# A change to a kernel

A Trainium2 kernel in Tile. Each change is traced through the code before it is run; then its result is given, and at the end why.

## The inputs

From the reference program:

~~~python
D_MODEL = 2048
BATCH = 1
SEQ = 256
DEPTH = 2
HEAD_DIM = 64
MIX_WIDTH = D_MODEL
RW_WIDTH = MIX_WIDTH // 2
AT_WIDTH = MIX_WIDTH - RW_WIDTH
RW_HEADS = RW_WIDTH // HEAD_DIM
AT_HEADS = AT_WIDTH // HEAD_DIM
GQA_GROUP = 4
AT_KV_HEADS = AT_HEADS // GQA_GROUP
KV_WIDTH = AT_KV_HEADS * HEAD_DIM
DECAY_RANK = max(32, int(round(1.8 * D_MODEL ** 0.5 / 32)) * 32)
ICLR_RANK = DECAY_RANK
WINDOW = 128
BLOCK = 128
ROPE_THETA = 10000.0
NORM_EPS = 1e-6
LNX_EPS = 64e-5
RW_SHIFT_WIDTH = 3 * RW_WIDTH + DECAY_RANK + ICLR_RANK
IN_COLS = RW_SHIFT_WIDTH + RW_WIDTH + AT_WIDTH + 2 * KV_WIDTH + AT_WIDTH
kernel_name = "hybrid_rwkv7_swa_sink_encoder"
_drawn_inputs = setup_inputs
def setup_inputs(seed: int = 0) -> dict:
    key = jax.random.key(seed)
    ks = jax.random.split(key, 18)
    f32 = jnp.float32
    nrm = lambda k, shape, s: jax.random.normal(k, shape, f32) * s
    x = nrm(ks[0], (BATCH, SEQ, D_MODEL), 1.0)
    positions = (jnp.arange(SEQ, dtype=jnp.int32)[None, :]
                 + jax.random.randint(ks[1], (BATCH, 1), 0, 1024, dtype=jnp.int32))
    norm_g = 1.0 + nrm(ks[2], (DEPTH, D_MODEL), 0.02)
    w_in = nrm(ks[3], (DEPTH, D_MODEL, IN_COLS), D_MODEL ** -0.5)
    shift_mu = jax.random.uniform(ks[4], (DEPTH, 2, RW_SHIFT_WIDTH), f32, 0.0, 0.5)
    profile = jnp.tile(-6.5 + 5.0 * jnp.linspace(0.0, 1.0, HEAD_DIM, dtype=f32) ** 0.85, RW_HEADS)
    w0 = profile + nrm(ks[5], (DEPTH, 2, RW_WIDTH), 0.1)
    decay_up = nrm(ks[6], (DEPTH, 2, DECAY_RANK, RW_WIDTH), 0.5 * DECAY_RANK ** -0.5)
    a0 = nrm(ks[7], (DEPTH, 2, RW_WIDTH), 0.1)
    iclr_up = nrm(ks[8], (DEPTH, 2, ICLR_RANK, RW_WIDTH), 0.5 * ICLR_RANK ** -0.5)
    k_k = 0.85 + nrm(ks[9], (DEPTH, RW_WIDTH), 0.02)
    k_a = 1.0 + nrm(ks[10], (DEPTH, RW_WIDTH), 0.02)
    r_k = nrm(ks[11], (DEPTH, RW_HEADS, HEAD_DIM), 0.1)
    lnx_g = 1.0 + nrm(ks[12], (DEPTH, RW_WIDTH), 0.02)
    lnx_b = nrm(ks[13], (DEPTH, RW_WIDTH), 0.02)
    sink = nrm(ks[14], (DEPTH, AT_HEADS), 0.5)
    w_out = nrm(ks[15], (DEPTH, MIX_WIDTH, D_MODEL), MIX_WIDTH ** -0.5)
    final_g = 1.0 + nrm(ks[16], (D_MODEL,), 0.02)
    return {"x": x, "positions": positions, "norm_g": norm_g, "w_in": w_in, "shift_mu": shift_mu,
            "w0": w0, "decay_up": decay_up, "a0": a0, "iclr_up": iclr_up, "k_k": k_k, "k_a": k_a,
            "r_k": r_k, "lnx_g": lnx_g, "lnx_b": lnx_b, "sink": sink, "w_out": w_out,
            "final_g": final_g}
def setup_inputs(seed=0):
    import zlib
    import numpy as np
    out = dict(_drawn_inputs(seed))
    spreads = {}
    factors = {'decay_up': 4.253,
     'k_k': 5.065,
     'k_a': 4.067,
     'lnx_g': 4.904,
     'lnx_b': 4.629,
     'sink': 8.0,
     'final_g': 2.905}
    for name, (base, spread) in spreads.items():
        noise = np.random.default_rng([zlib.crc32(name.encode()), seed]).standard_normal(out[name].shape)
        drawn = base * np.exp(spread * noise) if base else spread * noise
        out[name] = jnp.asarray(drawn.astype(out[name].dtype))
    for name, factor in factors.items():
        out[name] = (out[name] * factor).astype(out[name].dtype)
    return out
~~~

## The kernel

This version passes the check below. Parts that the changes do not touch are left out, as marked.

~~~python
from contextlib import ExitStack
import numpy as np
import concourse.bass as bass
import concourse.tile as tile
from concourse import mybir
from concourse._compat import with_exitstack
F32 = mybir.dt.float32
F32R = mybir.dt.float32r
F16 = mybir.dt.float16
BF16 = mybir.dt.bfloat16
U8 = mybir.dt.uint8
I32 = mybir.dt.int32
AF = mybir.ActivationFunctionType
ALU = mybir.AluOpType
AX = mybir.AxisListType
PSUM = bass.MemoryType.PSUM
D = 2048
T = 256
DEPTH = 2
RW = 1024
NKT = D // 128
NP = 8
RANK = 96
NORM_EPS = 1e-6
LNX_EPS = 64e-5
CHUNK = 64
NC = T // CHUNK
DECAY_C = -0.5 * float(np.exp(-0.5))
NEG = -1e30
P_NG, P_MU0, P_MU1, P_KK, P_KA, P_RK, P_LG, P_LB, P_A0 = 0, 16, 42, 68, 76, 84, 92, 100, 108
P_N = 124
NSH = 26
QG0 = 2 + 4 * 8 + 2
SLOTS = 12
STAGE_P = (([5], [3, 4, 5, 6, 7, 8, 9, 10, 11]), ([2], [0, 2]))
STAGE_P0 = (([], [10, 11]), ([2], [2, 4, 5, 7, 8, 9, 10, 11]))
STAGE_I = (list(range(SLOTS)), [0, 1])
STAGE_B = (list(range(1, 12)), [0, 1, 2, 3, 4, 5])
ATT = [
    [3, 9],
    [1, 3, 5, 7, 9, 11],
    [0, 2, 4, 6, 7, 9, 10, 11],
]
ROT = {0: [2, 3], 1: [], 7: [3, 6, 9], 8: [1, 4], 9: []}
PRIO_B = 95
PRIO_LO = 40
PRIO_TC = 400
PREFETCH = 2
WARM = 11
def _layout():
    names = ["ident", "ones", "cen", "gmf", "gmb"]
    off = {n: 128 * i for i, n in enumerate(names)}
    n = 128 * len(names)
    off["inv"] = n
    off["sgn"] = n + 1
    n += 2
    off["band"] = n
    n += 512
    off["lvl"] = n
    n += 64 * len(LEVELS)
    off["eye"] = n
    return off, n + 64
MAGIC = 12582912.0
PI_IN = 3.1415925
def split_const(v, bits, n):
    parts = []
    rest = float(v)
    for i in range(n):
        q = 2.0 ** (int(np.floor(np.log2(abs(rest)))) - bits + 1)
        p = np.round(rest / q) * q if i < n - 1 else float(np.float32(rest))
        parts.append(float(p))
        rest -= p
    return parts
LEVELS = [1, 2, 4, 8, 16, 32]
C_OFF, C_N = _layout()
C_KEEP = C_OFF["band"]
def make_consts():
    c = np.zeros((128, C_N), np.float32)
    r = np.arange(128)
    blk = (r[:, None] // 64 == r[None, :] // 64).astype(np.float32)
    put = lambda n, v: c.__setitem__((slice(None), slice(C_OFF[n], C_OFF[n] + v.shape[1])), v)
    put("ident", np.eye(128, dtype=np.float32))
    put("ones", np.ones((128, 128), np.float32))
    put("cen", np.eye(128, dtype=np.float32) - blk / 64.0)
    jj, tt = (r % 64)[:, None], np.arange(64)[None, :]
    put("gmf", np.concatenate([jj < tt, jj <= tt], 1).astype(np.float32))
    put("gmb", np.concatenate([jj > tt, jj >= tt], 1).astype(np.float32))
    band = np.zeros((128, 2, 256), np.float32)
    i, k = r[:, None], r[None, :]
    band[:, 0, 128:] = np.where(k <= i, 0.0, NEG)
    band[:, 1, :128] = np.where(k >= i, 0.0, NEG)
    put("band", band.reshape(128, 512))
    import jax.numpy as jnp
    inv = np.asarray(jnp.power(10000.0, -jnp.arange(32, dtype=jnp.float32) / 32))
    c[:, C_OFF["inv"]] = inv[r % 32]
    c[:, C_OFF["sgn"]] = np.where(r % 64 < 32, -1.0, 1.0)
    m = np.zeros((128, len(LEVELS), 2, 32), np.float32)
    row = r % 64
    cols = np.arange(64)
    for li, b in enumerate(LEVELS):
        lo = cols[(cols // b) % 2 == 0]
        up = cols[(cols // b) % 2 == 1]
        m[:, li, 0] = row[:, None] // b == lo[None, :] // b + 1
        m[:, li, 1] = row[:, None] // b == up[None, :] // b - 1
    put("lvl", m.reshape(128, -1))
    put("eye", (row[:, None] == cols[None, :]).astype(np.float32))
    return c
@with_exitstack
def hybrid_trunk_kernel(ctx, tc, xT, wi, wv, wo, par, fing, dup, iup, sink, pos, cst, out):
    nc = tc.nc
    V, A, G, PE, SY = nc.vector, nc.scalar, nc.gpsimd, nc.tensor, nc.sync
    def pool(name, bufs, **kw):
        return ctx.enter_context(tc.tile_pool(name=name, bufs=bufs, **kw))
    ctx.enter_context(tc.manual_schedule(engines={mybir.EngineType.PE}))
    cp = pool("cp", 1)
    wrp = pool("wrp", 3)
    wsp = pool("wsp", 2)
    sp = pool("sp", 1)
    big = pool("big", 4)
    dram = pool("dram", 1, space=bass.MemoryType.DRAM)
    ps_main = pool("ps_main", 2, space=PSUM)
    ps_c = pool("ps_c", 1, space=PSUM)
    ps_w = pool("ps_w", 2, space=PSUM)
    def wpair(name):
        return ps_w.tile([128, 2, 512], F32, tag="w", name=name)
    def wbank(name):
        return wpair(name)[:, 0]
    def st(tag, shape, dt=F32, bufs=1):
        return sp.tile([128, *shape], dt, tag=tag, name=tag, bufs=bufs)
    def pick(t, rows, off, *dims):
        a = t[rows]
        return bass.AP(tensor=a.tensor, offset=a.offset + off, ap=[a.ap[0], *dims])
    every = slice(0, 128)
    half = (slice(0, 64), slice(64, 128))
    NL = len(LEVELS)
    PR = cp.tile([128, DEPTH, P_N], F32, name="PR")
    C = cp.tile([128, C_KEEP], F32, name="C")
    cc = lambda n, w=128: C[:, C_OFF[n] : C_OFF[n] + w]
    ident, ones, cen = (cc(n) for n in ("ident", "ones", "cen"))
    gm = (cc("gmf"), cc("gmb"))
    def bigt(dt, name):
        return big.tile([128, NKT, T], dt, tag="big", name=name)
    def x_split(XH, XL, x, k, l):
        g = G0[:, k : k + 1] if l == 0 else PR[:, l, P_NG + k : P_NG + k + 1]
        A.activation(XH[:, k, :], x, AF.Copy, scale=g)
        V.scalar_tensor_tensor(XL[:, k, :], x, g, XH[:, k, :].bitcast(F32), op0=ALU.mult, op1=ALU.subtract)
    class Norm:
        def add(self, sums):
            self.ps = wpair("pr")
            pr = self.ps[:, :, 0:1]
            self.rt = rt = st("rt", [2])
            self.dg = st("dg", [2, 128])
            for i, a in enumerate(sums):
                for b in range(2):
                    PE.matmul(pr[:, b], a[:, b * 128 : (b + 1) * 128], ones[:, 0:1], start=(i == 0), stop=(i == len(sums) - 1))
            with tc.high_priority(offset=100):
                V.tensor_scalar(rt, pr[:, :, 0], 1.0 / D, NORM_EPS, op0=ALU.mult, op1=ALU.add)
                G.tensor_tensor(rt, rt, mhalf[:, 0:2], op=ALU.pow)
                for b in range(2):
                    V.tensor_scalar(self.dg[:, b, :], ident, rt[:, b : b + 1], None, op0=ALU.mult)
        def spread(self):
            pb = self.pb = self.ps[:, 0, T : 2 * T]
            for b in range(2):
                PE.matmul(pb[:, b * 128 : (b + 1) * 128], ones, self.dg[:, b, :], start=True, stop=True)
            self.rb = st("rb", [T])
            A.activation(self.rb, pb, AF.Copy)
    def wload(src):
        raw = wrp.tile([128, 1024], F32, tag="raw", name="raw")
        SY.dma_start(out=raw, in_=src)
        return raw
    def wsplit(raw):
        hi = wsp.tile([128, 1024], F32R, tag="hi", name="hi")
        lo = wsp.tile([128, 1024], F32R, tag="lo", name="lo")
        for i in range(2):
            q = slice(i * 512, (i + 1) * 512)
            A.activation(hi[:, q], raw[:, q], AF.Copy)
            with tc.high_priority(offset=PRIO_LO):
                V.tensor_tensor(lo[:, q], raw[:, q], hi[:, q].bitcast(F32), op=ALU.subtract)
        return hi, lo
    def halves(src, raws=None):
        return [lambda i=i: wsplit(raws[i] if raws else wload(src[i])) for i in range(2)]
    class InTurn:
        def __init__(self, engine):
            self.engine = engine
        def __getattr__(self, name):
            return lambda *a, **k: tc.keep_in_program_order(getattr(self.engine, name)(*a, **k))
    PA, PV = InTurn(A), InTurn(V)
    class Stream:
        def __init__(self):
            self.q = []
            self.ready = []
            self.timers = []
        def add(self, load, steps, done=None):
            self.q.append((load, steps, done))
        def later(self, n, fn):
            self.timers.append([n, fn])
# ... lines 197 to 215 left out
    S = Stream()
    def gemm(src, operands, evac, raws=None, begin=None, bank=None):
        box = []
        def step(kk):
            def f(w):
                if not box:
                    box.append(bank() if bank else ps_main.tile([128, T], F32, tag="m", name="pm"))
                    if begin:
                        begin()
                pm = box[0]
                rh, rl = operands()
                k = kk % 8
                wh, wl = w[0][:, k * 128 : (k + 1) * 128], w[1][:, k * 128 : (k + 1) * 128]
                PE.matmul(pm, wh, rh[:, kk, :], start=(kk == 0), stop=False)
                PE.matmul(pm, wh, rl[:, kk, :], start=False, stop=False)
                PE.matmul(pm, wl, rh[:, kk, :], start=False, stop=(kk == 15))
            return f
        ld = halves(src, raws)
        S.add(ld[0], [step(k) for k in range(8)])
        S.add(ld[1], [step(k) for k in range(8, 16)], lambda: evac(box[0]))
    first_w = [wrp.tile([128, 1024], F32, tag="raw", name="raw") for _ in range(2)]
    G0 = cp.tile([128, NKT], F32, name="G0")
# ... lines 238 to 246 left out
    mhalf = cp.tile([128, 4], F32, name="mhalf")
    V.memset(mhalf, -0.5)
    DP = cp.tile([128, DEPTH, NSH + 8 + 8 + 16], F32, name="DP")
    LV = cp.tile([128, NL, 2, 128], U8, name="LV")
    AB, AL, QF = (cp.tile([128, 2, NC, 64], F16, name=n) for n in ("AB", "AL", "QF"))
    MSK = cp.tile([128, NC, 64], F16, name="MSK")
    EYE, NEYE, EYE2 = (cp.tile([128, 64], F16, name=n) for n in ("EYE", "NEYE", "EYE2"))
    band = cp.tile([128, 512], BF16, name="band")
    BONES = cp.tile([128, 128], F32R, name="BONES")
    FG = cp.tile([128, NKT], F32, name="FG")
    SK = cp.tile([128, DEPTH * 16], F32, name="SK")
    COS = cp.tile([128, T], F32, name="COS")
    SIN = cp.tile([128, T], F32, name="SIN")
    def setup():
# ... lines 261 to 274 left out
        V.tensor_scalar(SK, SK, 8.0, None, op0=ALU.mult)
# ... lines 276 to 282 left out
        V.tensor_copy(band, cin[:, 0:512])
        A.activation(BONES, ones, AF.Copy, scale=0.0)
        for r in half:
            A.activation(BONES[r, r], ones[r, r], AF.Copy)
        V.tensor_copy(EYE, cin[:, 512 + 64 * NL : 576 + 64 * NL])
        V.tensor_scalar(NEYE, EYE, -1.0, None, op0=ALU.mult)
        V.tensor_scalar(EYE2, EYE, 2.0, None, op0=ALU.mult)
        yield
        AN = st("VA", [2, T])
# ... lines 292 to 295 left out
        yield
        def reduce_by(dst, src, period, bits, shift):
            PV.tensor_scalar(nn, src, 1.0 / period, shift, op0=ALU.mult, op1=ALU.add)
            yield
            PV.tensor_scalar(nn, nn, MAGIC, MAGIC, op0=ALU.add, op1=ALU.subtract)
            yield
            cur = src
            for p in split_const(period, bits, 4):
                PV.scalar_tensor_tensor(dst, nn, -p, cur, op0=ALU.mult, op1=ALU.add)
                cur = dst
                yield
        two_pi = 2.0 * np.pi
        yield from reduce_by(ang, ang, two_pi * 4096.0, 7, 0.0)
        for dst, shift, add in ((SIN, 0.0, 0.0), (COS, 0.25, np.pi / 2)):
            yield from reduce_by(dst, ang, two_pi, 11, shift)
            if add:
                PV.tensor_scalar(dst, dst, float(add), None, op0=ALU.add)
            PV.tensor_scalar(dst, dst, PI_IN, -PI_IN, op0=ALU.min, op1=ALU.max)
            yield
        for dst in (SIN, COS):
            PA.activation(dst, dst, AF.Sin)
        yield
        PV.tensor_scalar(SIN, SIN, C[:, C_OFF["sgn"] : C_OFF["sgn"] + 1], None, op0=ALU.mult)
        yield
    def window(n, *gens, groups=SLOTS):
        done = 0
        for i in range(groups):
            for g, at in gens:
                for _ in range(at.count(i)):
                    if g.__name__ == "scan_b":
                        with tc.high_priority(offset=PRIO_B):
                            next(g, None)
                    else:
                        next(g, None)
            upto = n * (i + 1) // groups
# ... lines 331 to 335 left out
    for l in range(DEPTH):
        L = Layer()
        L.xin = layers[-1].xd if layers else xT
        if l + 1 < DEPTH:
            L.xd = dram.tile([128, NKT, T], F32, tag=f"xd{l}", name=f"xd{l}")
        layers.append(L)
    end = Layer()
    def queue_inputs(l):
        L = layers[l]
        prm = lambda o, j: PR[:, l, o + j : o + j + 1]
        dpm = lambda o, j: DP[:, l, o + j : o + j + 1]
        def inproj(ct, evac, **kw):
            gemm(wi[l, ct], lambda: (L.XH, L.XL), evac, **kw)
        def shift_evac(j, place):
            def evac(pm):
                dst = place()
                u = st("u", [T], bufs=2)
                V.tensor_tensor(u, pm, L.norm.rb, op=ALU.mult)
                A.activation(dst, u, AF.Identity, scale=dpm(0, j))
                V.scalar_tensor_tensor(dst[:, 1:T], u[:, 0 : T - 1], prm(P_MU0, j), dst[:, 1:T], op0=ALU.mult, op1=ALU.add)
                V.scalar_tensor_tensor(dst[:, 0 : T - 1], u[:, 1:T], prm(P_MU1, j), dst[:, 0 : T - 1], op0=ALU.mult, op1=ALU.add)
            return evac
        def silu_evac(place):
            def evac(pm):
                g = st("g", [T], bufs=2)
                th = st("g", [T], bufs=2)
                V.tensor_tensor(g, pm, L.norm.rb, op=ALU.mult)
                A.activation(th, g, AF.Tanh, scale=0.5)
                V.scalar_tensor_tensor(place(), th, 1.0, g, op0=ALU.add, op1=ALU.mult)
            return evac
        def new(t, name, tag, bufs):
            def place():
                t[name] = st(tag, [T], bufs=bufs)
                return t[name]
            return place
        def xw_evac(pm):
            t = {}
            shift_evac(24, new(t, "xw", "kr", 4))(pm)
            xw = t["xw"]
            A.activation(xw[0:RANK, :], xw[0:RANK, :], AF.Tanh)
            V.memset(xw[RANK : RANK + 1, :], 1.0)
            L.TW = (st("TW", [T], F32R), st("acc", [T], F32R))
            split(L.TW, xw, RANK + 1)
        def xa_evac(pm):
            t = {}
            shift_evac(25, new(t, "xa", "kr", 4))(pm)
            L.XA = (st("XA", [T], F32R), st("rrot", [T], F32R))
            split(L.XA, t["xa"], RANK)
        def split(hl, x, rows):
            hi, lo = (a[0:rows] for a in hl)
            A.activation(hi, x[0:rows], AF.Copy)
            V.tensor_tensor(lo, x[0:rows], hi.bitcast(F32), op=ALU.subtract)
        if l == 0:
            inproj(0, lambda pm: S.later(29, lambda: xw_evac(pm)), raws=first_w, bank=lambda: wbank("pm")[:, 0:T])
            inproj(1, lambda pm: S.later(13, lambda: xa_evac(pm)))
        else:
            inproj(0, xw_evac)
            inproj(1, xa_evac)
        L.ts = [dict() for _ in range(NP)]
        def ups(p, t):
            def begin():
                for n, src, rows in (("iu", iup, RANK), ("du", dup, RANK + 1)):
                    t[n] = st("g", [2, 128], bufs=2)
                    SY.dma_start(out=t[n][0:rows], in_=src[l, :, :, p * 128 : (p + 1) * 128].rearrange("d r c -> r d c"))
            return begin
        def value_evac(p, t):
            ev = shift_evac(8 + p, new(t, "v", "vg", 8))
            def parts():
                for n, rows in (("iu", RANK), ("du", RANK + 1)):
                    raw = t[n]
                    t[n] = (st(n + "h", [2, 128], F32R), st(n, [2, 128], F32R))
                    hi, lo = (a[0:rows] for a in t[n])
                    PA.activation(hi, raw[0:rows], AF.Copy)
                    PV.tensor_tensor(lo, raw[0:rows], hi.bitcast(F32), op=ALU.subtract)
            def evac(pm):
                ev(pm)
                S.later(6, parts)
# ... lines 413 to 419 left out
        def rope_evac(place):
            def evac(pm):
# ... lines 422 to 425 left out
                CR, SR = rope
                raw = st("u", [T], bufs=2)
                rot = st("rrot", [T])
                A.activation(raw, pm, AF.Copy)
                for q in range(4):
                    SY.dma_start(out=rot[q * 32 : q * 32 + 32, :], in_=raw[(q ^ 1) * 32 : (q ^ 1) * 32 + 32, :])
                hi, lo = place()
                def turn():
                    PV.tensor_tensor(raw, raw, CR, op=ALU.mult)
                    PV.tensor_tensor(rot, rot, SR, op=ALU.mult)
                    PV.tensor_tensor(raw, raw, rot, op=ALU.add)
                def parts():
                    PA.activation(hi, raw, AF.Copy)
                    PV.tensor_tensor(lo, raw, hi.bitcast(F32), op=ALU.subtract)
                S.later(13, turn)
                S.later(15, parts)
            return evac
        pvs = []
        def v_step(kk, b):
            def f(w):
                if not pvs:
                    pvs.extend(ps_main.tile([128, T], F32, tag="m", name="pva") for _ in range(2))
                k = kk % 4
                wh, wl = (x[:, k * 256 : (k + 1) * 256] for x in w)
                tb = slice(b * 128, (b + 1) * 128)
                PE.matmul(pvs[b], L.XH[:, kk, tb], wh, start=(kk == 0), stop=False)
                PE.matmul(pvs[b], L.XH[:, kk, tb], wl, start=False, stop=False)
                PE.matmul(pvs[b], L.XL[:, kk, tb], wh, start=False, stop=(kk == 15))
            return f
        def v_evac():
            L.VA = st("VA", [2, 256])
            with tc.high_priority(offset=PRIO_B):
                A.activation(L.VA[:, 0, :], pvs[0], AF.Copy, scale=L.norm.rt[:, 0:1])
                V.tensor_scalar(L.VA[:, 1, :], pvs[1], L.norm.rt[:, 1:2], None, op0=ALU.mult)
        for qt in range(4):
            S.add(
                lambda qt=qt: wsplit(wload(wv[l, qt])),
                [v_step(qt * 4 + k, b) for k in range(4) for b in range(2)],
                v_evac if qt == 3 else None,
            )
        def k_place(m):
            def place():
                if m == 0:
                    L.KA = [st("KA", [2, T], F32R), [st(n, [T], F32R) for n in ("kd", "kkr")]]
                return L.KA[0][:, m, :], L.KA[1][m]
            return place
# ... lines 472 to 474 left out
        def q_place(j):
            def place():
                hi = st("kr", [T], F32R, bufs=4)
                lo = st(("iu", "du", "iuh", "duh")[j % 4], [T], F32R)
                L.tq[j]["q"] = (hi, lo)
                return hi, lo
            return place
        for n in ("q0", "q1", "q2", "q3", "g0", "q4", "g1", "q5", "g2", "q6", "g3", "q7", "g4", "g5", "g6", "g7"):
            j = int(n[1])
            if n[0] == "q":
                inproj(QG0 + 2 * j, rope_evac(q_place(j)))
            else:
                inproj(QG0 + 2 * j + 1, silu_evac(new(L.tq[j], "g", "vg", 8)))
    def queue_output(l):
        L = layers[l]
        last = l + 1 == DEPTH
        def tile_of(k):
            xs = []
            def begin():
                xs.append(st("vg", [T], bufs=8))
                SY.dma_start(out=xs[0], in_=L.xin[:, k, :])
            def evac(pm):
                if last and k == 0:
                    L.X2 = bigt(F32, "X2")
                x = L.X2[:, k, :] if last else xs[0]
                V.tensor_tensor(x, pm, xs[0], op=ALU.add)
                to = end if last else layers[l + 1]
                if k == 0:
                    to.norm = Norm()
                    to.acc = st("acc", [T])
                    if not last:
                        to.XH, to.XL = bigt(F32R, "XH"), bigt(F32R, "XL")
                if not last:
                    x_split(to.XH, to.XL, x, k, l + 1)
                    SY.dma_start(out=L.xd[:, k, :], in_=x)
                if k == 0:
                    A.activation(to.acc, x, AF.Square)
                else:
                    sq = st("mf", [T])
                    A.activation(sq, x, AF.Square)
                    if k < NKT - 1:
                        V.tensor_tensor(to.acc, to.acc, sq, op=ALU.add)
                    else:
                        to.sums = [to.acc, sq]
                if last:
                    A.activation(x, x, AF.Identity, scale=FG[:, k : k + 1])
                elif k == NKT - 1:
# ... lines 522 to 527 left out
    def layer(l):
        L = layers[l]
# ... lines 530 to 532 left out
        def mix_split(j, y, g2):
            mf = st("mf", [T])
            V.scalar_tensor_tensor(mf, y, 0.5, g2, op0=ALU.mult, op1=ALU.mult)
            A.activation(MH[:, j, :], mf, AF.Copy)
            V.tensor_tensor(ML[:, j, :], mf, MH[:, j, :].bitcast(F32), op=ALU.subtract)
        order = (list(range(NC)), list(range(NC - 1, -1, -1)))
        cs = lambda c: slice(c * 64, (c + 1) * 64)
        def low_rank(o, w, x):
            PE.matmul(o, w[0], x[0], start=True, stop=False)
            PE.matmul(o, w[0], x[1], start=False, stop=False)
            PE.matmul(o, w[1], x[0], start=False, stop=True)
        def high(x, tag):
            hl = st(tag, [2, T], F32R)
            PA.activation(hl[:, 0], x, AF.Copy)
            return hl
        def low(hl, x):
            PV.tensor_tensor(hl[:, 1], x, hl[:, 0].bitcast(F32), op=ALU.subtract)
        def head_sums(o, hl):
            for i in range(2):
                PE.matmul(o[:, 0:T], BONES, hl[:, i], start=(i == 0), stop=(i == 1))
        def scan_p(p, t):
# ... lines 554 to 561 left out
            LW = st("lw", [2 * T])
# ... lines 563 to 565 left out
            TH = st("th", [2 * T])
# ... lines 567 to 571 left out
            KR = st("kkr", [T])
# ... lines 573 to 583 left out
            PP = st("pp", [2, NC, 64])
            IP = st("ip", [2, NC, 64])
            PA.activation(PP.rearrange("p d c j -> p (d c j)"), LW, AF.Exp, scale=DECAY_C)
            PA.activation(IP.rearrange("p d c j -> p (d c j)"), LW, AF.Exp, scale=-DECAY_C)
            KD = st("kd", [T])
# ... lines 589 to 591 left out
            MV = st("mv", [2, NC, 2, 64], bufs=3)
            BK = st("bk", [2, NC, 3, 64])
# ... lines 594 to 596 left out
            PV.scalar_tensor_tensor(MV[:, 1, :, 0, 0:63], PP[:, 1, :, 1:64], -1.0, kr4[:, :, 0:63], op0=ALU.mult, op1=ALU.mult)
            PA.activation(MV[:, 0, :, 0, 0:1], kr4[:, :, 0:1], AF.Copy, scale=-1.0)
            PA.activation(MV[:, 1, :, 0, 63:64], kr4[:, :, 63:64], AF.Copy, scale=-1.0)
            PA.activation(km, TH, AF.Identity, scale=dpm(NSH, p), bias=dpm(NSH + 8, p))
            yield
            PV.scalar_tensor_tensor(dd(TH), dd(TH), 1.0, two(KD), op0=ALU.add, op1=ALU.mult)
            BK8 = BK.rearrange("p d c s j -> p (d c) s j")
            IP8 = IP.rearrange("p d c j -> p (d c) j")
            PV.scalar_tensor_tensor(BK8[:, :, 1, :], c8(TH), 0.5, IP8, op0=ALU.mult, op1=ALU.mult)
            yield
            PV.tensor_tensor(dd(km), dd(km), two(K), op=ALU.mult)
            PV.tensor_tensor(BK8[:, :, 2, :], c8(km), IP8, op=ALU.mult)
            PA.activation(BK8[64:128, :, 0, :], BK8[64:128, :, 2, :], AF.Copy)
            yield
            PV.tensor_tensor(
                MV[:, :, :, 1, :], R.rearrange("p (c j) -> p c j", j=64).unsqueeze(1).to_broadcast([128, 2, NC, 64]), PP, op=ALU.mult
            )
            PC = st("pc", [2, NC], bufs=3)
            PA.activation(PC[:, 0, :], PP[:, 0, :, 63], AF.Copy)
            PA.activation(PC[:, 1, :], PP[:, 1, :, 0], AF.Copy)
            t.update(BK=BK, MV=MV, PC=PC)
            yield
            PV.tensor_tensor(km[:, 0:T], km[:, 0:T], km[:, T : 2 * T], op=ALU.add)
            PV.scalar_tensor_tensor(km[:, 0:T], km[:, 0:T], prm(P_RK, p), R, op0=ALU.mult, op1=ALU.mult)
            yield
            bonus = high(km[:, 0:T], "th")
            yield
            low(bonus, km[:, 0:T])
            yield
            pb = wbank("pbn")
            head_sums(pb, bonus)
            yield
            t["bv"] = bv = st("bv", [T], bufs=3)
            PV.tensor_tensor(bv, pb[:, 0:T], VV, op=ALU.mult)
            yield
        def scan_i(p, t):
            VV, BK, MV = t["v"], t["BK"], t["MV"]
            flat = lambda x: x.rearrange("p d c j -> p (d c) j")
            GE = st("ge", [2, 2, NC, 2, 64], bufs=2)
            GE = [GE[:, h] for h in range(2)]
            GEd = lambda d: pick(GE[0], every, d * NC * 128, [2 * NC * 128, 2], [128, NC], [1, 128])
            for d in range(2):
                pg = wpair("pg")
                for c in range(NC):
                    for h in range(2):
                        PE.matmul(
                            pg[:, h, c * 128 : (c + 1) * 128],
                            BK[half[h], d, c, 1 - h : 3 - h, :].rearrange("p s j -> p (s j)"),
                            MV[half[h], d, c].rearrange("p s j -> p (s j)"),
                            start=True, stop=True,
                        )
                V.tensor_tensor(
                    GEd(d),
                    pg.rearrange("p h (c x) -> p h c x", c=NC),
                    gm[d].unsqueeze(1).unsqueeze(1).to_broadcast([128, 2, NC, 128]),
                    op=ALU.mult,
                )
                for h in range(2):
                    PA.activation(AB[half[h], d], GE[h][half[h], d, :, 0, :], AF.Copy)
            yield
            pt2 = wpair("pt")
            pts = [pt2[:, h] for h in range(2)]
            for b in range(2):
                for q in range(2):
                    for h in range(2):
                        PE.matmul(
                            pts[h][half[q], 384 + b * 64 : 448 + b * 64], VV[half[h], cs(2 * b + q)], cen[half[h], half[h]], start=True, stop=True
                        )
            BT = st("bt", [2, 2, 3, 64], bufs=2)
            for d in range(2):
                for i in range(3):
                    for h in range(2):
                        PE.transpose(
                            pts[h][:, (d * 3 + i) * 64 : (d * 3 + i + 1) * 64],
                            BK[half[h], d, order[d][i], 1 - h : 3 - h, :].rearrange("p s j -> p (s j)"),
                            ident[half[h], half[h]],
                        )
            A.activation(BT.rearrange("p h d i j -> p h (d i j)"), pt2[:, :, 0:384], AF.Copy)
            SUV = st("suv", [2, NC, 2, 64], bufs=2)
            t["SUV"] = SUV
            for h in range(2):
                for q in range(2):
                    A.activation(
                        pick(SUV, half[1 - h], q * 128 + h * 64, [NC * 128, 2], [256, 2], [1, 64]),
                        pts[h][half[q], 384:512].rearrange("p (b x) -> p b x", b=2).unsqueeze(1).to_broadcast([64, 2, 2, 64]), AF.Copy,
                    )
            def low_rows():
                for h in range(2):
                    PV.tensor_tensor(
                        flat(AL[half[h]]), GE[h][half[h]].rearrange("p d c s j -> p (d c) s j")[:, :, 0, :], flat(AB[half[h]]), op=ALU.subtract
                    )
            def key_rows():
                for h in range(2):
                    c3 = lambda x: pick(x, half[h], 0, [NC * 128 - 128, 2], [128, 3], [1, 64])
                    PA.activation(
                        c3(GE[h][:, 0, 1:NC].rearrange("p c s j -> p (c s j)")), c3(MV[:, 0, 1:NC].rearrange("p c s j -> p (c s j)")), AF.Copy
                    )
            TC = st("tv", [2, NC, 64], F16)
            TT = st("tt", [2, NC, 64], F16)
            for x in (TC, TT):
                V.tensor_copy(flat(x), EYE.unsqueeze(1).to_broadcast([128, 2 * NC, 64]))
            t.update(GE=GE, BT=BT)
            dch = [(d, c, h) for c in range(NC) for d in range(2) for h in range(2)]
            hq = lambda x, d, c, h: x[half[h], d, c, :]
            hx = lambda x, d, c, h: x[half[h ^ d], d, c, :]
            def turn(ps, b):
                for d, c, h in dch:
                    PE.matmul(
                        ps[half[h ^ d], d, c * 32 : (c + 1) * 32], hq(TC, d, c, h),
                        pick(EYE, half[h], (1 - d) * b, [2 * b, 32 // b], [1, b]), start=True, stop=True,
                    )
                return lambda: A.activation(
                    pick(TT, every, b, [T - b, 2], [2 * b, 128 // b], [1, b]), ps.rearrange("p d (n b) -> p d n b", b=b), AF.Copy
                )
            for li, b in enumerate(LEVELS):
                part = lambda x, o: pick(x, every, o, [T + (b if o == 0 else -b), 2], [2 * b, 128 // b], [1, b])
                t_sub = lambda x: part(x, 0)
                t_mask, v_mask = (LV[:, li, ::o, :].rearrange("p s (n b) -> p s n b", b=b) for o in (1, -1))
                sub = lambda x, r, d, c, o: pick(x, half[r], d * T + c * 64 + o, [2 * b, 32 // b], [1, b])
                narrow = lambda o, r, c: o[half[r], c * 32 : (c + 1) * 32]
                flat4 = lambda x: x.rearrange("p d (n b) -> p d n b", b=b)
                pq = wpair("pq")
                if li in (1, 2):
                    (low_rows, key_rows)[li - 1]()
                if li == 0:
                    for d, c, h in dch:
                        PE.matmul(narrow(pq[:, 0, d * 128 :], h, c), hq(AB, d, c, h), sub(TC, h, d, c, d * b), start=True, stop=True)
                    for h in range(2):
                        PE.matmul(pq[half[1 - h], 1, 0:T], EYE[half[h]], AB[half[h], 1].rearrange("p c j -> p (c j)"), start=True, stop=True)
                    V.copy_predicated(t_sub(TC), t_mask, flat4(pq[:, 0, 0:256].rearrange("p (d x) -> p d x", d=2)))
                    one = lambda x, o: pick(x, every, o, [2 * b, 128 // b], [1, b])
                    V.copy_predicated(one(TT, b), v_mask[:, 0], one(AB, b))
                    V.copy_predicated(one(TT, T), v_mask[:, 1], one(pq[:, 1], 0))
                    yield
                    continue
                for d, c, h in dch:
                    PE.matmul(narrow(pq[:, d], h ^ d, c), hq(AB, d, c, h), sub(TC, h, d, c, d * b), start=True, stop=True)
                turned = li > 1 and turn(pq[:, :, 128:256], LEVELS[li - 1])
                A.activation(t_sub(QF), flat4(pq[:, :, 0:128]), AF.Copy)
                if turned:
                    turned()
                yield
                pd = wpair("pd")
                for d, c, h in dch:
                    PE.matmul(narrow(pd[:, d], h, c), hx(TT, d, c, h), sub(QF, h ^ d, d, c, d * b), start=True, stop=True)
                with tc.high_priority(offset=PRIO_TC):
                    V.copy_predicated(t_sub(TC), t_mask, flat4(pd[:, :, 0:128]))
                yield
            pf = wpair("pf")
            turned = turn(pf[:, :, 256:384], LEVELS[-1])
            o = lambda d, c, h: pf[half[h ^ d], d, c * 64 : (c + 1) * 64]
            for d in range(2):
                for h in range(2):
                    PE.matmul(
                        pf[half[h ^ d], d, 0:T], NEYE[half[h]], TC[half[h], d].rearrange("p c j -> p (c j)"), start=True, stop=False, skip_group_check=True
                    )
            for d, c, h in dch:
                PE.matmul(o(d, c, h), hq(AB, d, c, h), hq(TC, d, c, h), start=False, stop=False, skip_group_check=True)
                PE.matmul(o(d, c, h), hq(AL, d, c, h), hq(TC, d, c, h), start=False, stop=True, skip_group_check=True)
            FN = st("q16", [2, NC, 64], F16)
            A.activation(FN.rearrange("p d c j -> p d (c j)"), pf[:, :, 0:T], AF.Copy)
            turned()
            yield
            pn = wpair("pn")
            for d in range(2):
                for h in range(2):
                    PE.matmul(
                        pn[half[h], d, 0:T], EYE2[half[h ^ d]], TT[half[h ^ d], d].rearrange("p c j -> p (c j)"), start=True, stop=False, skip_group_check=True
                    )
            for d, c, h in dch:
                PE.matmul(pn[half[h], d, cs(c)], hx(FN, d, c, h), hx(TT, d, c, h), start=False, stop=True, skip_group_check=True)
            VF = st("vf", [2, NC * 64])
            A.activation(VF, pn[:, :, 0:T], AF.Copy)
            t["VF"] = VF
            yield
        def scan_b(p, t):
            GE, MV, BT, SUV, PC, bv = (t[n] for n in ("GE", "MV", "BT", "SUV", "PC", "bv"))
            for i in range(NC):
                ci = [order[d][i] for d in range(2)]
                here = lambda h, i=i: pick(SUV, half[h], i * 128 + h * 64, [NC * 128 + (NC - 1 - 2 * i) * 128, 2], [1, 64])
                pc = ps_c.tile([128, 3, 2, 64], F32, tag="c", name="pcc")
                pS = pc[:, 2]
                for d in range(2):
                    for h in range(2):
                        r = half[1 - h] if i == 0 else every
                        PE.matmul(pc[half[h], 0, d, :], GE[h][r, d, ci[d], 0, :], SUV[r, d, ci[d], h, :], start=True, stop=True)
                RH = st("rh", [2, 64], bufs=2)
                A.activation(RH, pc[:, 0], AF.Copy)
                yield
                if i > 0:
                    for d in range(2):
                        for h in range(2):
                            PE.matmul(
                                py[half[h], ci[d], :], MV[half[h], d, ci[d], 1, :], SUV[half[h], d, ci[d], h, :],
                                start=False, stop=False, skip_group_check=True,
                            )
                for d in range(2):
                    for h in range(2):
                        PE.matmul(pc[half[h], 1, d, :], t["VF"][half[h], d, cs(ci[d])], RH[half[h], d, :], start=True, stop=True)
                if 0 < i < NC - 1:
                    for h in range(2):
                        PE.matmul(pS[half[h]], ident[half[h], half[h]], here(h), start=True, stop=False, skip_group_check=True)
                for h in range(2):
                    A.activation(here(h), pc[half[h], 1], AF.Copy)
                yield
                if i == 0:
                    pyt = ps_c.tile([128, 512], F32, tag="y", name="py")
                    py = pyt[:, 0:256].rearrange("p (c j) -> p c j", j=64)
                if i < NC - 1:
                    for d in range(2):
                        for h in range(2):
                            PE.matmul(pS[half[h], d, :], BT[:, h, d, i, :], SUV[:, d, ci[d], h, :], start=(i == 0), stop=True, skip_group_check=True)
                    for h in range(2):
                        V.tensor_tensor(
                            here(h, i + 1), pS[half[h]], pick(PC, half[h], i, [2 * NC - 1 - 2 * i, 2], [0, 64]), op=ALU.mult
                        )
                for d in range(2):
                    for h in range(2):
                        PE.matmul(
                            py[half[h], ci[d], :], GE[h][:, d, ci[d], 1, :], SUV[:, d, ci[d], h, :],
                            start=(i == 0 and d == 0), stop=(i >= NC // 2), skip_group_check=True,
                        )
                if i < NC - 1:
                    yield
            ysq = st("ysq", [NC, 64])
            yv = st("yv", [NC])
            for c in range(NC):
                A.activation(ysq[:, c], py[:, c], AF.Square, accum_out=yv[:, c : c + 1])
            V.tensor_scalar(yv, yv, 1.0 / 64, LNX_EPS, op0=ALU.mult, op1=ALU.add)
            G.tensor_tensor(yv, yv, mhalf, op=ALU.pow)
            yield
            PV.tensor_tensor(ysq, py, yv.unsqueeze(2).to_broadcast([128, NC, 64]), op=ALU.mult)
            yield
            pz = pyt[:, T : 2 * T]
            for c in range(NC):
                for h in range(2):
                    PE.matmul(pz[half[h], cs(c)], ysq[half[h], c, :], ident[half[h], half[h]], start=True, stop=True)
            Zt = st("t1", [T], bufs=3)
            A.activation(Zt, pz, AF.Identity, scale=prm(P_LG, p), bias=prm(P_LB, p))
            yield
            PV.tensor_tensor(Zt, Zt, bv, op=ALU.add)
            PV.scalar_tensor_tensor(Zt, Zt, 0.5, t["gr"], op0=ALU.mult, op1=ALU.mult)
            yield
            PA.activation(MH[:, p, :], Zt, AF.Copy)
            yield
            PV.tensor_tensor(ML[:, p, :], Zt, MH[:, p, :].bitcast(F32), op=ALU.subtract)
            yield
        chains = {}
        def scans(w):
            gens = []
            prep = [(w, STAGE_P0[w])] if w < 2 else [(2, STAGE_P[1]), (1, STAGE_P[0])]
            stages = [(lag, scan_p, at[0]) for lag, at in prep]
            stages += [(4, scan_b, STAGE_B[1]), (3, scan_i, STAGE_I[1]), (3, scan_b, STAGE_B[0])]
            stages += [(2, scan_i, STAGE_I[0])]
            stages += [(lag, scan_p, at[1]) for lag, at in prep]
            for lag, scan, at in stages:
                p = w - lag
                if 0 <= p < NP:
                    if (scan, p) not in chains:
                        chains[scan, p] = scan(p, L.ts[p])
                    gens.append((chains[scan, p], at))
            return gens
        def scores(j):
            m, g = divmod(j, 4)
            t = L.tq[j]
            Sc = t["S"] = st("mv", [2, 2, 264], bufs=3)
            ps2 = wpair("pscr")
            pss = [ps2[:, h] for h in range(2)]
            qh, ql = t["q"]
            for q in range(2):
                tq = slice(q * 128, (q + 1) * 128)
                for a, hi in ((qh, 0), (ql, 0), (qh, 1)):
                    for h in range(2):
                        k = L.KA[1][m][half[h]] if hi else L.KA[0][half[h], m, :]
                        PE.matmul(pss[h][:, q * 256 : (q + 1) * 256], a[half[h], tq], k, start=(a is qh and not hi), stop=bool(hi))
            for h in range(2):
                hd = l * 16 + (2 * m + h) * 4 + g
                sk = SK[:, hd : hd + 1]
                ps = pss[h]
                mx = st("mx", [2], bufs=2)
                A.activation(Sc[:, h, :, 256:257], sk.unsqueeze(1).to_broadcast([128, 2, 1]), AF.Copy)
                for q in range(2):
                    V.tensor_tensor_reduce(
                        out=Sc[:, h, q, 0:256], in0=ps[:, q * 256 : (q + 1) * 256], in1=band[:, q * 256 : (q + 1) * 256],
                        scale=1.0, scalar=-3e38, op0=ALU.add, op1=ALU.max, accum_out=mx[:, q : q + 1],
                    )
# ... lines 883 to 889 left out
        def flip(j):
            t = L.tq[j]
            t["P"] = []
            pp2 = wpair("ppt")
            for h in range(2):
                for kb in range(2):
                    for q in range(2):
                        PE.transpose(pp2[:, h, kb * 256 + q * 128 : kb * 256 + (q + 1) * 128], t["S"][:, h, q, kb * 128 : (kb + 1) * 128], ident)
            for h in range(2):
                P = st("ip" if h else "pp", [2, 256])
                t["P"].append(P)
                A.activation(P.rearrange("p a b -> p (a b)"), pp2[:, h], AF.Copy)
        def values(j):
            m, g = divmod(j, 4)
            t = L.tq[j]
            po = wbank("po")[:, 0:T]
            for kb in range(2):
                for h in range(2):
                    kv = 2 * m + h
                    PE.matmul(po[half[h], :], L.VA[:, kb, kv * 64 : (kv + 1) * 64], t["P"][h][:, kb, :], start=(kb == 0), stop=(kb == 1))
            mix_split(8 + j, po, t["g"])
# ... lines 911 to 924 left out
        for w in range(NP + 2):
            window(64, *scans(w), *([(setup_, ROT.get(w, [3, 6, 10, 10]))] if l == 0 else []))
        att = attend()
        window(64, *scans(NP + 2), (att, ATT[0]))
# ... lines 929 to 936 left out
    for _ in range(WARM):
        PE.matmul(idle, zeros[:, 0:128], zeros, start=True, stop=True)
    L0 = layers[0]
    L0.norm = Norm()
# ... lines 941 to 944 left out
    ACC = st("mv", [4 * T], bufs=3)
    for q in range(4):
# ... lines 947 to 949 left out
        else:
            SQ = st("mv", [4 * T], bufs=3)
# ... lines 952 to 972 left out
    for a, b in ((0, 2), (2, 4), (4, 8), (8, 12), (12, 16)):
        x = X2[:, a:b, :]
        rb = end.norm.pb if b == 2 else end.norm.rb
        V.tensor_tensor(x, x, rb.unsqueeze(1).to_broadcast([128, b - a, T]), op=ALU.mult)
        SY.dma_start(out=out[:, a:b, :], in_=x)
_KV_HEADS = 4
def _arrays(x, positions, norm_g, w_in, shift_mu, w0, decay_up, a0, iclr_up, k_k, k_a, r_k, lnx_g, lnx_b, sink, w_out, final_g):
    f = lambda a: np.asarray(a)
    x, w_in, w_out, shift_mu = f(x), f(w_in), f(w_out), f(shift_mu)
    L = w_in.shape[0]
    SH = 3 * RW + 2 * RANK
# ... lines 984 to 992 left out
    def tile_of(w, cols):
        t = np.zeros((L, D, 128), w.dtype)
        t[:, :, : len(cols)] = w[:, :, cols]
        return t.reshape(L, 2, 8, 128, 128).transpose(0, 1, 3, 2, 4).reshape(L, 2, 128, 1024)
    tiles = [3 * RW + np.arange(RANK), 3 * RW + RANK + np.arange(RANK)]
# ... lines 998 to 1035 left out
def kernel(**inputs):
    import concourse.bacc as bacc
    from concourse.bass_utils import run_bass_kernel_spmd
    arrays = {n: np.ascontiguousarray(a) for n, a in _arrays(**inputs).items()}
    nc = bacc.Bacc("TRN2", target_bir_lowering=False, num_devices=1)
    args = [nc.dram_tensor(n, a.shape, mybir.dt.from_np(a.dtype), kind="ExternalInput").ap() for n, a in arrays.items()]
    out = nc.dram_tensor("out", (128, NKT, T), F32, kind="ExternalOutput").ap()
    with tile.TileContext(nc) as tc:
        hybrid_trunk_kernel(tc, *args, out)
    r = run_bass_kernel_spmd(nc, [arrays], core_ids=[0])
    o = np.asarray(r.results[0]["out"])
    return np.ascontiguousarray(o.transpose(1, 0, 2).reshape(D, T).T).reshape(1, T, D)
~~~

## The check

Each version is built for the chip and then run in the instruction-level simulator with its race detector on. The run must end, and the outputs must be finite and agree with the reference within bounds. A version can fail by a data race, a semaphore race, a deadlock, NaN or inf, wrong values, a read of memory that it has not written, or a refusal by the build. The simulator fills memory that was never written with NaN and refuses most reads of bytes that still belong to an earlier tile. Tile gives a tile its slot at its first write; tiles of one tag take their slots in the order in which the code first writes them, while other ready work may be reordered; a deadlock over slots is found when the kernel is built. The race detector takes semaphore waits and drains, with what follows from them, as order. Queue order serves between TensorE's matmuls and transposes, except in the row-tile case below; on another engine it does not order a compute instruction's write after an earlier compute instruction's read, whatever the distance. It also counts as data races, when nothing orders them, two engines on one PSUM bank and 32-partition quadrant, reads included; two matmuls from different row tiles of one tiling mode into one bank and quadrant; and two Pool instructions in which different Q7 cores both read or both write the same 16 partitions, the cores being counted from each operand's start partition. A wait on an engine's compute instruction covers its earlier compute instructions. Most reads of SBUF or PSUM bytes last written under another tensor's name are refused, padding included.

## Change 1, to the kernel above

~~~diff
--- before.py
+++ after.py
@@ -33,7 +33,7 @@
 QG0 = 2 + 4 * 8 + 2
 SLOTS = 12
 STAGE_P = (([5], [3, 4, 5, 6, 7, 8, 9, 10, 11]), ([2], [0, 2]))
-STAGE_P0 = (([], [10, 11]), ([2], [2, 4, 5, 7, 8, 9, 10, 11]))
+STAGE_P0 = (([], [10, 11]), ([2], [2, 4, 5, 7, 8, 10, 11]))
 STAGE_I = (list(range(SLOTS)), [0, 1])
 STAGE_B = (list(range(1, 12)), [0, 1, 2, 3, 4, 5])
 ATT = [
@@ -743,7 +743,8 @@
                     V.copy_predicated(t_sub(TC), t_mask, flat4(pd[:, :, 0:128]))
                 yield
             pf = wpair("pf")
-            turned = turn(pf[:, :, 256:384], LEVELS[-1])
+            pv = ps_c.tile([128, 3, 2, 64], F32, tag="c", name="pv")
+            turned = turn(pv[:, 0:2].rearrange("p a b j -> p a (b j)"), LEVELS[-1])
             o = lambda d, c, h: pf[half[h ^ d], d, c * 64 : (c + 1) * 64]
             for d in range(2):
                 for h in range(2):
~~~

### Trace

1. The diff, hunk by hunk.
- Hunk 1: `STAGE_P0[1][1]` drops slot 9, going from 8 entries to 7. It alters how many times `next` is called on the `scan_p` generator of p=0 in window w=1.
- Hunk 2: in `scan_i`, the last `turn` writes a new tile `pv` [128,3,2,64] F32 in pool `ps_c` (bufs=1), tag "c", shared with `pcc` of `scan_b`. Before, it wrote `pf[:, :, 256:384]`.

2. How many steps does `scan_p` of p=0 receive? In `scans(w)`, `prep = [(w, STAGE_P0[w])] if w < 2`, so lag=w and p=0.
- w=0: `[]` and `[10, 11]`, 2 steps.
- w=1: `[2]` plus the second list, 1+8=9 before, 1+7=8 after.
- w=2: `prep = [(2, STAGE_P[1]), (1, STAGE_P[0])]`; lag 2 gives p=0 with `[2]` and `[0, 2]`, 3 steps.
- Total for p=0: 14 before, 13 after.
- For p=1: lag 1 at w=2 gives 1+9=10 steps, lag 2 at w=3 gives 3, total 13.

The later heads also get 13 steps, and `scan_b` reads `t["bv"]`, set in the last segment. So 13 steps run the generator to its end, and p=0 had one spare.

3. The count suffices; does the placement? After the change p=0 has 10 steps before w=2, the same as p=1 has before its lag-2 window. The remaining steps fall at slots 0, 2, 2, and `scan_i` starts at slot 0 of that window (`(2, scan_i, STAGE_I[0])`).
- Counting back from the end: segment 13 is `bv`, 12 is `head_sums`, 11 is `low`, 10 is `high`, 9 is the `km` sum, 8 holds `t.update(BK=BK, MV=MV, PC=PC)`.
- `scan_i` needs `v`, `BK`, `MV`, all set by step 8, inside w=1.
- The "th" tile `bonus` of p=0 (step 10, w=1) is read at step 12, w=2 slot 2, in the lag-2 `[2]` entry that leads the list. The p=1 generator runs its first step at slot 2, after it; the line that allocates `TH` lies in that first part. This is the placement p=1 already has against p=2.

The bodies of `window` and the first part of `scan_p` are partly left out. On the printed lines hunk 1 leaves no missing producer.

4. Shape of `pv`. `pv[:, 0:2]` is [128,2,2,64], rearranged to [128,2,128], the shape of the old slice. `turn` writes `ps[half[h ^ d], d, c*32:(c+1)*32]`; c=0..3 covers 128 columns, and both d and both halves are written before the copy into `TT` reads them. The tile is 1536 B, equal to `pcc`, so the bank count is unchanged.

5. When does `pv` live? `scan_i` segments: 1 for GE; segment 2 through level 0; levels 1 to 5 give two each (3 to 12); segment 13 holds `pf` and `turned()`; 14 holds `pn`. Segments 1 to 12 run at lag 2, and segment 13 at lag 3, slot 0. `pv` is written and read within segment 13.

6. Does the single "c" slot deadlock? `scan_b` segments: i=0 is 1 to 3, i=1 is 4 to 6, i=2 is 7 to 9, i=3 is 10, 11, and 12. Lag 3 runs slots 1 to 11, so segments 1 to 11. The last access to `pc` of i=3 is `A.activation(here(h), pc[half[h], 1], ...)` in segment 11; in segment 12 `if i < NC - 1` is false, so `pS` is untouched. The slot is therefore free at slot 0 of the next window, and the next `pcc` comes at slot 1, after `turned()` was traced. No cycle forms.

7. Which banks do the `turn` matmuls hit? `wpair` is [128,2,512] F32, so in `pf` index d selected a 2 KiB bank. In `pv` d=0 lies at bytes 0 to 511 and d=1 at 512 to 1023 of one bank. The operands `hq(TC, d, c, h)` and `EYE[half[h]]` start at partition 64h, so h names the row tile. The order of `dch` for c=0:
- (d0,h0): rows 0-63, output partitions 0-63.
- (d0,h1): rows 64-127, output 64-127.
- (d1,h0): rows 0-63, output `half[1]`, 64-127.
- (d1,h1): rows 64-127, output 0-63.

Before, each bank and half saw one row tile: bank 0 has half h from tile h, bank 1 half 1-h from tile h. Now (d0,h1) and (d1,h0) are neighbours, from different row tiles, both 64 by 64, into one bank and quadrants 2 and 3. The pattern repeats for c=1 to 3.

8. Does anything order them? The columns are disjoint, so no data dependency exists, and both are on TensorE, where Tile gives queue order only. The Trainium skill, "PSUM — Partial Sum Buffer", states that different row tiles cannot access one bank at once and that software must synchronize them. No wait stands between them. In `scan_b` the same bank is safe because `pc[half[h], 1, d, :]` ties output half to row tile h for both d.

9. Weighing. Hunk 1 closes on the count of 13; the slot closes at segment 11. The row-tile conflict of step 7 arises on every schedule, first at p=0 of layer 0, window w=3. The forecast is a data race on the `pv` bank.

Verdict before the run: it fails with a data race (chance of passing: 6 in 100).

### Result

The version failed with a data race.

~~~text
PsumBankConflict: PSUM bank conflict (core 0): PE WRITE(pv_1730) and the earlier PE WRITE(pv_1730) both use PSUM bank 2, partitions 64-95, and nothing orders them: the earlier instruction is PE instruction #1258 and engine PE is only synchronized with PE instructions through #1236. PSUM collision: two Tensor Engine matmuls from different row tiles (stationary operands at SBUF partitions 64 and 0, tiling mode 64x64) write the same PSUM bank quadrant (partitions 64-127 and 64-127) without ordering. The PE array runs different row tiles of one tiling mode concurrently; on trn2 this is NRT error 1004 (PSUM_COLLISION) at 4 or more fp32 columns per matmul and silently wrong sums at 1-2 columns.
Prior Instruction I-1732 :  PE Matmult out=[dt.float32@pv_1730_set+24576:[[384, 64], [1, 32]]] in=[dt.float16@EYE_106_set+4128:[[64, 64], [1, 32]], dt.float16@tv_1107_set+32768:[[512, 64], [1, 64]]] start_tensor_calc=True stop_tensor_calc=True tile_size=(64, 64) tile_position=(64, 64) ldweights=False 
Current Instruction I-1733 :  PE Matmult out=[dt.float32@pv_1730_set+24704:[[384, 64], [1, 32]]] in=[dt.float16@EYE_106_set:[[64, 64], [1, 32]], dt.float16@tv_1107_set+256:[[512, 64], [1, 64]]] start_tensor_calc=True stop_tensor_calc=True tile_size=(64, 64) tile_position=(0, 64) ldweights=False 
~~~

## Trying a fix

Step 7 found it: I-1732 (row tile 64) and I-1733 (row tile 0) are its neighbours (d0,h1) and (d1,h0) in `pv`, partitions 64-127. A repair must order the two directions; reusing `pv`'s columns after a ScalarE read does so without another bank.

~~~diff
--- before.py
+++ after.py
@@ -745,5 +745,16 @@
             pf = wpair("pf")
             pv = ps_c.tile([128, 3, 2, 64], F32, tag="c", name="pv")
-            turned = turn(pv[:, 0:2].rearrange("p a b j -> p a (b j)"), LEVELS[-1])
+            tp = pv[:, 0].rearrange("p a j -> p (a j)")
+            b = LEVELS[-1]
+            for d in range(2):
+                for c in range(NC):
+                    for h in range(2):
+                        PE.matmul(
+                            tp[half[h ^ d], c * 32 : (c + 1) * 32], hq(TC, d, c, h),
+                            pick(EYE, half[h], (1 - d) * b, [2 * b, 32 // b], [1, b]), start=True, stop=True,
+                        )
+                A.activation(
+                    pick(TT, every, (b, T)[d], [2 * b, 128 // b], [1, b]), tp.rearrange("p (n b) -> p n b", b=b), AF.Copy
+                )
             o = lambda d, c, h: pf[half[h ^ d], d, c * 64 : (c + 1) * 64]
             for d in range(2):
@@ -757,5 +768,4 @@
             FN = st("q16", [2, NC, 64], F16)
             A.activation(FN.rearrange("p d c j -> p d (c j)"), pf[:, :, 0:T], AF.Copy)
-            turned()
             yield
             pn = wpair("pn")
~~~

Within one direction each half of `pv` has one row tile. The first copy waits for all d=0 matmuls, and every d=1 matmul overwrites columns that copy reads, so it waits for the copy. `TT` offsets `b` and `T` match the old pattern's two starts. The new round trip adds no slot and closes no cycle, since the copy needs only earlier PE work. The main risk is a conflict at a later handover between `pv` and `pcc`, or one from the shifted schedule; both look closed. Chance of passing: 87 in 100.

The patched version passed the check.

The run confirms that the patched version passes in the simulator; it was not run on a chip. The patch cures the fault: a ScalarE read of `tp` separates the two row tiles' writes to each half. It gives up any overlap of the d=0 and d=1 matmuls, and one copy into `TT` becomes two. A repair need not order the two directions, as the text before the patch has it: sending only d=1 to `pf[:, 1, 256:384]` would put them in different banks. No run tested that. No run tested hunk 1 alone.

## Why change 1 failed

The rule comes from the message and from the Trainium skill, "PSUM — Partial Sum Buffer": different row tiles of one tiling mode may not write one bank and quadrant at once, and software must order them. Before the change `wpair` was [128,2,512], so d selected the bank and, within `turn`, each bank half was written by one row tile.

A chip would be harmed too: these matmuls write 32 columns, and the page and the message both give error 1004 from 4 columns up (not run on a chip).

The trace in hindsight. Step 7 decided it: it placed d=0 and d=1 of `pv` in one bank and named the pair that the message reports. Step 8 holds on the fault as well: both matmuls are on TensorE, where Tile gives queue order only. Its last sentence gives only part of why `scan_b` is safe. At `i == 0`, `pc[half[h], 0, d, :]` is written from operands on `half[1 - h]`, the other row tile. The matmuls into `pc[half[h], 1, d, :]` read `RH`, which ScalarE copies from `pc[:, 0]`, so they wait for those writes. Step 3 has one false detail: `STAGE_P[0]` is `([5], [3, 4, 5, 6, 7, 8, 9, 10, 11])`, so in w=2 the p=1 generator runs its first step at slot 3, not at slot 2. That is still after the read at slot 2, so the conclusion of step 3 stands.

Steps 2 and 3 rested on the partly left-out `scan_p`, for its number of segments and where `TH` is first written; the loop of `window` that steps the entries by slot is printed. The patched version keeps the shortened `STAGE_P0`, which settles the doubt of steps 2 and 3 in the simulator, together with the patch. Both the failing and the patched version were built with `pv` under tag "c", so step 6's finding of no slot deadlock holds. The "window w=3" of step 9 is not named by the message.

To carry over. When a matmul output moves from a two-bank PSUM tile into a one-bank tile, list the operands' start partition, the output partitions and the bank for all matmuls that only queue order separates, neighbours or not. An index such as `half[h ^ d]` can then bring two row tiles into one bank and quadrant, even with disjoint columns.
